# A change to a kernel

A Trainium2 kernel in raw Bass. Each change is traced through the code before it is run; then its result is given, and at the end why.

## The inputs

From the reference program:

~~~python
D_MODEL = 1024
BATCH = 1
SEQ = 256
DEPTH = 2
MEM_LEN = 256
POOL_WIDTH = D_MODEL // 2
POOL_GROUPS = 4
POOL_WINDOWS = (2, 4, 8, 16)
POOL_GROUP_IN = POOL_WIDTH // POOL_GROUPS
POOL_GROUP_OUT = D_MODEL // POOL_GROUPS
CONV_WIDTH = D_MODEL // 2
CONV_KERNEL = 31
IN_COLS = POOL_WIDTH + 2 * CONV_WIDTH + 2 * D_MODEL
N_XHEADS = 4
XHEAD_DIM = D_MODEL // N_XHEADS
D_FF = 2816
N_EXPERTS = 8
TOP_K = 2
N_DENSE = (DEPTH + 1) // 2
N_MOE = DEPTH // 2
EPS = 1e-6
kernel_name = "hybrid_pool_conformer_xattn_moe_trunk"
_drawn_inputs = setup_inputs
def setup_inputs(seed: int = 0) -> dict:
    key = jax.random.key(seed)
    ks = iter(jax.random.split(key, 32))
    f32 = jnp.float32
    def w(shape, fan_in):
        return jax.random.normal(next(ks), shape, f32) * (fan_in ** -0.5)
    def gain(shape):
        return 1.0 + 0.01 * jax.random.normal(next(ks), shape, f32)
    def bias(shape):
        return 0.01 * jax.random.normal(next(ks), shape, f32)
    return {
        "x": jax.random.normal(next(ks), (BATCH, SEQ, D_MODEL), f32),
        "mem": jax.random.normal(next(ks), (BATCH, MEM_LEN, D_MODEL), f32),
        "g_mix": gain((DEPTH, D_MODEL)),
        "w_in": w((DEPTH, D_MODEL, IN_COLS), D_MODEL),
        "w_pool": w((DEPTH, POOL_GROUPS, POOL_GROUP_IN, POOL_GROUP_OUT), POOL_GROUP_IN),
        "pool_scale": 1.0 + 0.02 * jax.random.normal(next(ks), (DEPTH, D_MODEL), f32),
        "w_dw": w((DEPTH, CONV_KERNEL, 1, CONV_WIDTH), CONV_KERNEL),
        "b_dw": bias((DEPTH, CONV_WIDTH)),
        "conv_ln_g": gain((DEPTH, CONV_WIDTH)),
        "conv_ln_b": bias((DEPTH, CONV_WIDTH)),
        "w_conv_out": w((DEPTH, CONV_WIDTH, D_MODEL), CONV_WIDTH),
        "w_mix_out": w((DEPTH, D_MODEL, D_MODEL), D_MODEL),
        "g_xattn": gain((DEPTH, D_MODEL)),
        "g_mem": gain((DEPTH, D_MODEL)),
        "w_xq": w((DEPTH, D_MODEL, D_MODEL), D_MODEL),
        "w_xkv": w((DEPTH, D_MODEL, 2 * D_MODEL), D_MODEL),
        "w_xo": w((DEPTH, D_MODEL, D_MODEL), D_MODEL),
        "g_ffn": gain((DEPTH, D_MODEL)),
        "w_ffn_gu": w((N_DENSE, D_MODEL, 2 * D_FF), D_MODEL),
        "w_ffn_down": w((N_DENSE, D_FF, D_MODEL), D_FF),
        "w_router": w((N_MOE, D_MODEL, N_EXPERTS), D_MODEL),
        "b_router": bias((N_MOE, N_EXPERTS)),
        "w_moe_gu": w((N_MOE, N_EXPERTS, D_MODEL, 2 * D_FF), D_MODEL),
        "w_moe_down": w((N_MOE, N_EXPERTS, D_FF, D_MODEL), D_FF),
        "g_final": gain((D_MODEL,)),
    }
def setup_inputs(seed=0):
    import zlib
    import numpy as np
    out = dict(_drawn_inputs(seed))
    spreads = {}
    factors = {'g_mix': 3.067,
     'conv_ln_g': 6.317,
     'conv_ln_b': 4.026,
     'g_xattn': 8.0,
     'g_mem': 8.0,
     'g_final': 185.002,
     'g_ffn': 8.0,
     'b_router': 64.0}
    for name, (base, spread) in spreads.items():
        noise = np.random.default_rng([zlib.crc32(name.encode()), seed]).standard_normal(out[name].shape)
        drawn = base * np.exp(spread * noise) if base else spread * noise
        out[name] = jnp.asarray(drawn.astype(out[name].dtype))
    for name, factor in factors.items():
        out[name] = (out[name] * factor).astype(out[name].dtype)
    return out
~~~

## The kernel

This version passes the check below. Parts that the changes do not touch are left out, as marked.

~~~python
import math
from contextlib import ExitStack
import concourse.bass as bass
from concourse import mybir
F32 = mybir.dt.float32
F32R = mybir.dt.float32r
I32 = mybir.dt.int32
ALU = mybir.AluOpType
ACT = mybir.ActivationFunctionType
X_AXIS = mybir.AxisListType.X
P = 128
EPS = 1e-6
UNIT = 2048
RING_A = 4
RING_M = 11
HL = 3
WARM = 7
WARM_UP = (11, 7)
HALF = P // 2
LIGHT = (1, 3, 5, 7)
# ... lines 21 to 30 stand in the diff
        self.of = {}
        self.before = {}
        self.last = [None] * 8
    def add(self, label, bank):
        self.used[bank] += 1
        assert label not in self.of, label
        self.of[label] = (bank, self.used[bank])
        self.before[label], self.last[bank] = self.last[bank], label
def stream_plan(depth, n_blocks):
    units = []
    for L in range(depth):
# ... lines 42 to 44 left out
        units += [("gate", L, j) for j in range(8)]
# ... lines 46 to 70 left out
def trunk(nc, x, mem, g_mix, w_in, w_pool, pool_scale, w_dw, b_dw, conv_ln_g, conv_ln_b, w_conv_out,
# ... lines 72 to 74 left out
    S = x.shape[1]
    KC = D // P
# ... lines 77 to 79 left out
    TAPS = w_dw.shape[1]
# ... lines 81 to 85 left out
    FF = w_ffn_down.shape[1]
# ... lines 87 to 93 left out
    index = {u: n for n, u in enumerate(units)}
# ... lines 95 to 113 left out
    for (kind, L, j) in units:
# ... lines 115 to 118 left out
        elif kind == "gate":
# ... lines 120 to 172 left out
            plan_norm("mix", 1)
            plan.add(("chunk1", 1), 1)
    plan.add(("logits",), 1)
# ... lines 176 to 199 stand in the diff
        def sem(name):
            return ctx.enter_context(nc.semaphore(name))
        bank = [ctx.enter_context(nc.psum_tensor(f"bank{b}", [P, 512], F32)) for b in range(8)]
# ... lines 203 to 213 left out
        _, qTh, _, kTl, vl, arena = share(
            [("below", [P, QKV], F32), ("qTh", [P, 8, S], F32R), ("between", [P, 8, S], F32), ("kTl", [P, 8, S], F32R),
             ("vl", [P, NT, D], F32R)],
            [("arena", [P, RING_M * UNIT], F32)])
        raw = [arena[:, s * UNIT:(s + 1) * UNIT] for s in range(RING_M)]
        at = RING_A * UNIT
        def carve(n):
            nonlocal at
            at += n
            assert at <= RING_M * UNIT
# ... lines 224 to 245 left out
        WH, _, gain_home, _, extra = share(
            [("WH", [P, HL, UNIT], F32R)],
            [("first", [P, D], F32), ("gain_home", [P, D], F32), ("middle", [P, UNIT], F32), ("extra", [P, UNIT], F32)])
# ... lines 249 to 251 left out
        MH, ML, hThm, hTlm, spare, hTf, xT = share(
            [("MH", [P, KC * S], F32R), ("ML", [P, KC * S], F32R)],
            [("hThm", [P, D], F32R), ("hTlm", [P, D], F32R), ("spare", [P, UNIT], F32)],
            [("hTf", [P, 2 * D], F32)],
            [("xT", [P, KC, S], F32)])
        SH, SL, ysb, sgm, yh, yl, upper_r, ones_r = share(
# ... lines 258 to 278 left out
        hotT_heavy, hotT_light = XL[:, 0:NT, P:2 * P], XL[:, NT:2 * NT, P:2 * P]
# ... lines 280 to 367 left out
        y_out, y_lo, turn_scattered, x_sum, loop_gated = (sem(n) for n in (
            "y_evicted", "y_low_evicted", "turn_scattered", "x_summed", "loop_gated"))
        hotT_turned, hotT_ready = sem("one_hot_turned"), sem("one_hot_turned_ready")
        nit_ready, PM_ready, PM0_ready, PT_ready, g_hi, g_lo, out_ready, stored = (
# ... lines 372 to 379 left out
            "light_hT_turned", "light_hT_ready"))
        part_landed = [sem(f"part_landed{s}") for s in range(RING_M)]
# ... lines 382 to 393 stand in the diff
        light_rows, PT_turned = sem("light_rows_turned"), sem("PT_turned")
        ROUTE_RANK, ROUTE_DIFF, ROUTE_COUNT, ROUTE_PICK, ROUTE_SORT = 9, 12, 13, 14, 24
# ... lines 396 to 400 left out
        def upto(turn, each, first):
            return turn * each + first
        def heavy(turn, each, first):
            if isinstance(turn, int) and turn <= LOOP_FROM:
                return (turn + 1) // 2 * each + first
            return turn * each + (first - LOOP_FROM // 2 * each)
        def mfull(label, turn):
            b, k = per.of[label]
            return bank_full[b], heavy(turn, per.used[b], base[b] + k)
        def bk(label):
            return bank[plan.of[label][0]]
        def mbk(label):
            return bank[per.of[label][0]]
        def last_result(kind, L, j):
            if kind in ("a", "b", "pin", "gate", "k", "q"):
# ... lines 416 to 428 left out
        for u in units:
            n_used += last_result(*u) is None
            used_at.append(n_used)
        used_base, n_used, moe_used = n_used, 0, []
        def moe_result(i):
            return {RING_M - 1: ("g", MP - 1), 2 * RING_M - 1: ("u", MP - 1), NM - 1: ("y", 1)}.get(i)
        for i in range(NM):
            n_used += moe_result(i) is None
# ... lines 437 to 441 left out
        def mthrough(i, turn):
            off, label = i // NM, moe_result(i % NM)
            if label:
                b, k = per.of[label]
                return bank_full[b], heavy(turn, per.used[b], off * per.used[b] + base[b] + k)
            return unit_used, heavy(turn, used_per, off * used_per + used_base + moe_used[i % NM])
        def light_through(stage, k, nth):
            last = k == (10 if stage == 2 else KC - 1)
            if last:
                return (light_y, nth + 1) if stage == 2 else (light_gu, nth * 2 * NS + stage * NS + NS)
            return light_used, nth * 24 + 7 * stage + k + 1
# ... lines 453 to 456 left out
        part = chunk_sums[:, 0:512].rearrange("p (c s) -> p c s", c=2)
# ... lines 458 to 496 left out
        def mread(label, back, turn):
            kind, *r = label
            s, n, k = {
# ... lines 500 to 503 left out
                "rowsT": lambda b: (g_lo, 2, 4 + b + 1),
            }[kind](*r)
            return s, (upto if kind in ("y", "rowsT") else heavy)(turn, n, k - n * back)
        def wsrc(kind, L, j):
            if kind in ("a", "b", "pin", "gate"):
                c0 = {"pin": 0, "a": CW, "b": 2 * CW, "gate": 3 * CW}[kind] + j * 256
# ... lines 510 to 527 left out
        def wdst(kind, slot):
            r = raw[slot]
            if kind in ("a", "b", "pin", "gate", "k", "q"):
# ... lines 531 to 540 left out
        def light_place(stage, c):
            if c < UNIT:
                return (spare, c) if stage == 0 else (arena, 10 * UNIT + c)
            if stage == 0:
                return arena, c - UNIT
            if c < 2 * UNIT:
                return extra, c - UNIT
            return (spare, c - 2 * UNIT) if c < 3 * UNIT else (arena, c - 3 * UNIT)
        def light_cols(stage, c, w):
            tile, at = light_place(stage, c)
            last_tile, last = light_place(stage, c + w - 1)
# ... lines 552 to 560 stand in the diff
                cuts = {0, w}
                for start in (r * FF + o, r * FF + FF // 2 + o):
                    for edge in ((UNIT,), (UNIT, 2 * UNIT, 3 * UNIT))[stage]:
# ... lines 564 to 574 left out
        def rows_T(b, turn):
            at = LIGHT_ROWS if isinstance(turn, int) and turn in LIGHT else ROWS_BANK
            return bank[at[b]][:, :].rearrange("p (c s) -> p c s", c=4)
        def scatter_groups(banks, by_tile=False):
            groups = [(m, t, banks[2 * m + t]) for m in range(2) for t in range(NT)]
            return sorted(groups, key=lambda g: g[1]) if by_tile else groups
# ... lines 581 to 584 left out
        def _(sp):
# ... lines 586 to 598 left out
            for n, (kind, L, j) in list(enumerate(units))[2:]:
# ... lines 600 to 613 left out
            def load_down(e, u):
                src = w_moe_down[0][bass.ds(e, 1), u * 256:u * 256 + 256].rearrange("o (p k) n -> (o p) (k n)", k=2)
                sp.dma_start(raw[u], src).then_inc(part_landed[DOWN_SEM[u]], 16)
# ... lines 617 to 620 left out
            def load_light_down(e, u):
                half = FF // 2
                if u == 10:
                    for k, landed in enumerate((part_landed[LIGHT_DOWN_SEM[u]], last_half)):
                        src = w_moe_down[0][bass.ds(e, 1), half * k + half - P:half * k + half]
# ... lines 626 to 628 left out
                f0 = u // 5 * half + u % 5 * 256
                src = w_moe_down[0][bass.ds(e, 1), f0:f0 + 256].rearrange("o (p k) n -> (o p) (k n)", k=2)
                sp.dma_start(light_unit(u), src).then_inc(part_landed[LIGHT_DOWN_SEM[u]], 16)
            def load_light_turn(e, turn, nth):
# ... lines 633 to 638 stand in the diff
                for r in range(1, KC):
                    heavy_down((r * FF + FF - UNIT - 1) // UNIT)
                    load_light_row(e, 0, r, 0, FF, part_landed[r])
                heavy_down(RING_M - 1)
                load_light_row(e, 1, 0, 0, UNIT, slot_landed)
                sp.wait_ge(*(mthrough(-HL, turn) if isinstance(turn, int) else (y_out, upto(turn, 2, 2))))
                load_light_row(e, 1, 0, UNIT, FF, extra_landed)
                load_light_row(e, 1, 1, 0, 2 * UNIT - FF, extra_landed)
                sp.wait_ge(*light_through(0, 0, nth))
                load_light_row(e, 1, 1, 2 * UNIT - FF, FF, part_landed[0])
                sp.wait_ge(*light_through(0, 1, nth))
                load_light_row(e, 1, 2, 0, 3 * UNIT - 2 * FF, part_landed[1])
                load_light_row(e, 1, 2, 3 * UNIT - 2 * FF, FF, part_landed[1])
                for r in range(3, KC):
# ... lines 653 to 659 stand in the diff
                        sp.sem_inc(part_landed[KC - 1], 16)
                    load_light_down(e, u)
            def load_first_row(e):
# ... lines 663 to 666 left out
            def row_end(r):
                return (r * FF + FF - 1) // UNIT
            def load_turn(e, turn, gate_rows=True):
# ... lines 670 to 677 stand in the diff
                        load_row(e, 0, r)
                    else:
                        load_first_row(e)
                for r in range(KC):
                    sp.wait_ge(lo_ready, heavy(turn, NM, NA + row_end(r) + 1))
                    load_row(e, 1, r)
                for u in range(RING_M):
                    sp.wait_ge(lo_ready, heavy(turn, NM, NA + RING_M + u + 1))
                    load_down(e, u)
            last_dense = {i: max(n for n in range(NA) if n % RING_A == i) for i in range(RING_A)}
            for r in (0, 3, 1, 2, 4, 5, 6, 7):
                if r < 3:
                    for i in range(r * FF // UNIT, min(RING_A - 1, row_end(r)) + 1):
# ... lines 691 to 699 left out
            for turn in range(1, LOOP_FROM):
                if turn in LIGHT:
                    load_light_turn(expert_at(turn + 1), turn, LIGHT.index(turn))
# ... lines 703 to 706 left out
            with sp.Fori(LOOP_FROM, n) as it:
                load_turn(sp.value_load(order[0:1, bass.ds(it - LOOP_FROM, 1)], min_val=0, max_val=NE - 1), it)
            load_light_turn(expert_at(NE), n, LIGHT.index(NE - 1))
# ... lines 710 to 720 left out
        for n, (kind, L, j) in enumerate(units):
# ... lines 722 to 725 left out
        def lights_before(turn):
            return turn // 2 if isinstance(turn, int) else LOOP_FROM // 2
        def row_in(stage, r, turn):
            return part_landed[r], upto(turn, 48, 16 * stage + 16 + light_extra(r, lights_before(turn)))
        def down_in(u, turn):
            s = DOWN_SEM[u]
            return part_landed[s], upto(turn, 48, 48 + light_extra(s, lights_before(turn))) if s < KC else upto(turn, 16, 16)
        def light_row_in(stage, r, turn, nth):
# ... lines 734 to 859 left out
        def _(act):
# ... lines 861 to 871 left out
            def squares(N, src, pieces, ready):
                for i, (m, t) in enumerate(pieces):
                    act.wait_ge(*ready(i, t))
                    ms = slice(m * 512, m * 512 + 512)
# ... lines 876 to 935 left out
            a.activation(WH[:, 0, 0:1024], raw[0][:, 0:1024], ACT.Copy).then_inc(hi_half, 1)
            act.wait_ge(vec_ready, 1)
            for b in range(4):
                mix_hi(0, b)
                if b == 1:
                    act.wait_ge(raw_landed[0], 16)
                    a.activation(WH[:, 0, 1024:2048], raw[0][:, 1024:2048], ACT.Copy).then_inc(hi_ready, 1)
            act.dma_start(wr[:, :, :], w_router[0].rearrange("(k p) e -> p k e", p=P)).then_inc(router_in, 16)
            hi(1)
            for n, (kind, L, j) in enumerate(units):
# ... lines 946 to 967 left out
                if kind == "gate":
                    act.wait_ge(*full(("gate", L, j)))
# ... lines 970 to 977 left out
                if (kind, L, j) in (("b", 0, 1), ("gu", 0, 5)):
                    ML = 0 if kind == "b" else 1
# ... lines 980 to 1126 left out
            def rows_hi(b, turn, rows_full, whole, half):
                act.wait_ge(*rows_full)
                if half and not whole:
                    rows = bank[ROWS_BANK[b]][:, 0:4 * HALF].rearrange("p (c s) -> p c s", c=4)
                    for m, done in enumerate((g_hi, g_lo)):
                        kk = 4 * b + 2 * m
                        a.activation(XF[:, kk:kk + 2, P:P + HALF], rows[:, 2 * m:2 * m + 2, :],
                                     ACT.Copy).then_inc(done, 1)
                elif half:
                    a.activation(XF[:, 4 * b:4 * b + 4, P:P + HALF], rows_T(b, turn)[:, :, 0:HALF], ACT.Copy)
                if whole:
                    a.activation(XH[:, 4 * b:4 * b + 4, 0:P], rows_T(b, turn), ACT.Copy).then_inc(g_hi, 1)
            def hotT_copy(turn, home, turned):
                act.wait_ge(hotT_turned, upto(turn, 1, 2))
                a.activation(home, turned.rearrange("p (t s) -> p t s", t=NT), ACT.Copy).then_inc(hotT_ready, 1)
            def light_scalar(turn, nth, last=False):
                act.wait_ge(turn_scattered, upto(turn, 4, 0))
                for j in range(NS):
                    act.wait_ge(light_gu, nth * 2 * NS + j + 1)
                    a.activation(light_sg(j), bank[LIGHT_G[j]][:, 0:SEGS[j][1]], ACT.Silu).then_inc(light_silu, 1)
                for j, (o, w) in enumerate(SEGS):
                    act.wait_ge(light_T, nth * NS + j + 1)
                    a.activation(hTf[:, o:o + w], bank[LIGHT_G[j]][:, 0:w], ACT.Copy).then_inc(light_hT, 1)
                if last:
                    act.wait_ge(PT_turned, 1)
                    a.activation(PT, bank[LIGHT_ROWS[0]][:, 0:S].rearrange("p (t s) -> p t s", t=NT),
                                 ACT.Copy).then_inc(PT_ready, 1)
                else:
                    hotT_copy(turn, hotT_heavy, bank[HOT_BANK][:, 0:S])
# ... lines 1156 to 1170 stand in the diff
                        act.wait_ge(*row_in(0, 0, turn))
                    act.wait_ge(*part_in(i, turn))
                    act.wait_ge(*mthrough(i - HL, turn))
                    a.activation(WH[:, (NA + i) % HL, :], raw[i % RING_M], ACT.Copy).then_inc(hi_ready, 1)
# ... lines 1175 to 1177 left out
                def hT_hi_m(j):
                    act.wait_ge(*mfull(("hT", j), turn))
                    if j >= 2:
                        act.wait_ge(*mthrough(2 * RING_M + 2 * j - 3, turn))
                    o = j % 2 * 512
                    a.activation(hThm[:, o:o + MWID[j]], mbk(("hT", j))[:, 0:MWID[j]], ACT.Copy).then_inc(hT_hi, 1)
                def rows_hi_m(b):
                    rows_hi(b, turn, mfull(("rowsT", b), turn), *next_rows)
                if not (isinstance(turn, int) and turn == 0):
# ... lines 1187 to 1189 left out
                for i in range(NM):
                    if i and i + 2 < NM:
                        hi_m(i + 2)
                    if i == 9:
                        if not (isinstance(turn, int) and turn == 0):
                            act.wait_ge(turn_scattered, upto(turn, 4, 0))
# ... lines 1196 to 1199 left out
                    if i in HT_AT:
                        hT_hi_m(HT_AT.index(i))
                    if i == FIRST_HOT_AT + 3 and isinstance(turn, int) and turn == 0:
                        act.wait_ge(hotT_turned, 1)
                        a.activation(hotT_heavy, bank[FIRST_HOT_BANK][:, 0:S].rearrange("p (t s) -> p t s", t=NT),
                                     ACT.Copy).then_inc(hotT_ready, 1)
                    if i in ROWS_AT:
                        rows_hi_m(ROWS_AT.index(i))
                        if i == ROWS_AT[0] and isinstance(turn, int):
                            hotT_copy(turn, hotT_light, bank[HALF_HOT_BANK][:, S:2 * S])
                for m in range(2):
                    act.wait_ge(*mfull(("y", m), turn))
                    a.activation(yh[:, m * 512:m * 512 + 512], bank[3 + m][:, :], ACT.Copy).then_inc(y_out, 1)
                if not isinstance(turn, int):
                    hotT_copy(turn, hotT_heavy, bank[LOOP_HOT_BANK][:, 0:S])
            for turn in range(LOOP_FROM):
                if turn in LIGHT:
                    light_scalar(turn, LIGHT.index(turn))
                else:
                    turn_scalar(turn, (turn + 1 not in LIGHT, turn + 1 in LIGHT))
            act.wait_ge(nit_ready, 1)
            n = act.value_load(n_it[0:1, 0:1], min_val=NE - 1, max_val=2 * NE - 1)
            with act.Fori(LOOP_FROM, n) as it:
                act.wait_ge(tab_ready, it - (LOOP_FROM - 1))
                a.activation(cnts[:, 3:4], cnts[:, 2:3], ACT.Silu).then_inc(tab_ready, 1)
                turn_scalar(it, (True, True))
            light_scalar(n, LIGHT.index(NE - 1), True)
# ... lines 1227 to 1232 left out
            ms = slice(0, 512)
# ... lines 1234 to 1237 left out
            act.dma_start(out[0].rearrange("(t p) d -> p t d", p=P)[:, 0, ms], xn[:, 0, ms]).then_inc(stored, 16)
        @block.vector
        def _(dve):
# ... lines 1241 to 1285 left out
            def conv_taps(L, count):
                for _ in range(count):
# ... lines 1288 to 1290 left out
                    half, i = divmod(i, 2 * TAPS)
                    k, c = divmod(i, 2)
                    c += 2 * half
                    if k == 0:
                        if c % 2 == 0:
                            dve.wait_ge(cu_ready, 2 * L + half + 1)
# ... lines 1297 to 1303 left out
            def sum_chunks(src, done_so_far):
                v.tensor_tensor(part, src[:, 0:2, :], src[:, 2:4, :], ALU.add).then_inc(csum, 1)
                dve.wait_ge(csum, done_so_far + 1)
                v.tensor_tensor(part[:, 0, :], part[:, 0, :], part[:, 1, :], ALU.add).then_inc(csum, 1)
# ... lines 1308 to 1342 left out
            def x_with_gain(m, t):
                dve.wait_ge(sq_done, 4 * norm_id("ffn", 1) + 2 * m + t + 1)
                ms = slice(m * 512, m * 512 + 512)
                v.tensor_tensor(xn[:, t, ms], xs[:, t, ms], gain_rows[:, ms], ALU.mult).then_inc(x_gained, 1)
# ... lines 1347 to 1374 left out
            for n, (kind, L, j) in enumerate(units):
# ... lines 1376 to 1405 left out
                if (kind, L, j) in (("pin", 0, 0), ("gu", 0, 5)):
                    ML = 0 if kind == "pin" else 1
# ... lines 1408 to 1626 left out
            def gather_lo(banks, want):
                for b in banks:
# ... lines 1629 to 1633 left out
                    ins.then_inc(g_lo, 1)
# ... lines 1635 to 1647 left out
            def sort_experts(part):
                if part == 0:
                    link(v.scalar_tensor_tensor(SLOT, FEW, -float(NE - 1), SLOT, ALU.mult, ALU.add))
                    link(v.tensor_scalar(CAP, FEW, -float(HALF), float(P), ALU.mult, ALU.add))
                if part == 1:
# ... lines 1653 to 1657 left out
                if part == 2:
# ... lines 1659 to 1662 left out
                if part == 3:
# ... lines 1664 to 1667 left out
            def rows_lo(b, turn, whole, half):
                if not whole:
                    return
# ... lines 1671 to 1678 stand in the diff
                                           ALU.add).then_inc(x_sum, 1)
            def result_lo(turn, m, count):
                dve.wait_ge(y_out, upto(turn, 2, 2 + m + count))
                ms = slice(m * 512, m * 512 + 512)
                v.tensor_tensor(yl[:, ms], bank[3 + m][:, :], yh[:, ms].bitcast(F32), ALU.subtract).then_inc(y_lo, count)
            def static_gate(turn):
                dve.wait_ge(dispatch, GATE_STEPS)
                return turn_gate[:, :, turn]
            def gate_in_loop(turn):
                def step(ins, k):
                    ins.then_inc(loop_gated, 1)
                    dve.wait_ge(loop_gated, upto(turn, 4, k))
                dve.wait_ge(turn_hot, upto(turn, HOT_STEPS, HOT_STEPS))
# ... lines 1692 to 1695 left out
            def one_hot(block, before, slots):
                if isinstance(block, int):
                    dve.wait_ge(dispatch, PLACE_STEPS)
                    v.tensor_scalar(turn_slot, place[:, :], float(1 - P * block), None, ALU.add).then_inc(turn_hot, 1)
                else:
                    v.tensor_scalar(turn_slot, turn_slot, float(-P), None, ALU.add).then_inc(turn_hot, 1)
                dve.wait_ge(turn_hot, before(1))
                line = iota[:, 0:slots].unsqueeze(1).to_broadcast([P, P // slots, slots])
                hot = PM[:, :, :].rearrange("p t (r s) -> p t r s", s=slots)
                for t in range(NT):
                    v.tensor_scalar(hot[:, t], line, turn_slot[:, t:t + 1], None, ALU.is_equal).then_inc(turn_hot, 1)
                dve.wait_ge(turn_hot, before(1 + NT))
                for t in range(NT):
                    v.scalar_tensor_tensor(hot[:, t], line, turn_slot[:, NT + t:NT + t + 1], hot[:, t], ALU.is_equal,
                                           ALU.add).then_inc(turn_hot, 1)
            def one_hot_next(turn, slots):
                dve.wait_ge(g_lo, upto(turn, 2, 4))
                dve.wait_ge(hotT_turned, upto(turn, 1, 1))
                one_hot(turn + 1, lambda k: upto(turn, HOT_STEPS, HOT_STEPS + k), slots)
            def light_vector(turn, nth, last=False):
                if last:
                    dve.wait_ge(dispatch, DISPATCH_STEPS)
                    dve.wait_ge(g_lo, upto(turn, 2, 4))
                    dve.wait_ge(hotT_turned, upto(turn, 1, 1))
                    for t in range(NT):
                        ins = v.tensor_scalar(PM[:, t, :].rearrange("p (r s) -> p r s", r=2),
                                              iota[:, 0:HALF].unsqueeze(1).to_broadcast([P, 2, HALF]),
                                              cur[:, 0, t:t + 1], cur[:, 1, t:t + 1], ALU.is_equal, ALU.mult)
                    ins.then_inc(PM_ready, 1)
                else:
                    one_hot_next(turn, P)
                    add_turn(turn - 1, scatter_groups(HEAVY_SCATTER), static_gate(turn - 1))
                for j, (o, w) in enumerate(SEGS):
                    dve.wait_ge(light_silu, nth * NS + j + 1)
                    dve.wait_ge(light_gu, nth * 2 * NS + NS + j + 1)
                    v.tensor_tensor(light_sg(j), light_sg(j), bank[LIGHT_U[j]][:, 0:w], ALU.mult).then_inc(light_h, 1)
# ... lines 1732 to 1739 stand in the diff
                    v.tensor_tensor(WL[:, (NA + i) % HL, :], raw[i % RING_M],
                                    WH[:, (NA + i) % HL, :].bitcast(F32), ALU.subtract).then_inc(lo_ready, 1)
                def hT_lo_m(j):
# ... lines 1743 to 1750 left out
                                    ).then_inc(h_ready, 1)
                if not (isinstance(turn, int) and turn == 0):
                    h0 = NA % HL
# ... lines 1754 to 1765 stand in the diff
                    if i and i + 2 < NM:
                        lo_m(i + 2)
                    if isinstance(turn, int) and turn == 0 and i < 4:
                        sort_experts(i)
                    if i == FIRST_HOT_AT and isinstance(turn, int) and turn == 0:
                        dve.wait_ge(g_lo, 4)
                        one_hot(0, lambda k: k, P)
                    if i == LOOP_GATE_AT and not isinstance(turn, int):
                        gate_in_loop(turn)
                    if i == HOT_AT:
                        one_hot_next(turn, HALF if isinstance(turn, int) else P)
                    if i in HT_AT and i > 21:
                        hT_lo_m(HT_AT.index(i))
# ... lines 1779 to 1781 left out
                    if i in ROWS_AT:
                        rows_lo(ROWS_AT.index(i), turn, *next_rows)
                for m in range(2):
                    result_lo(turn, m, 1)
                if not isinstance(turn, int):
                    add_turn(turn, scatter_groups(LOOP_SCATTER), loop_gate)
            for turn in range(LOOP_FROM):
                if turn in LIGHT:
                    light_vector(turn, LIGHT.index(turn))
                else:
                    turn_vector(turn, (turn + 1 not in LIGHT, turn + 1 in LIGHT))
            dve.wait_ge(nit_ready, 1)
            n = dve.value_load(n_it[0:1, 0:1], min_val=NE - 1, max_val=2 * NE - 1)
            dve.sem_inc(loop_gated, 4 * LOOP_FROM)
            with dve.Fori(LOOP_FROM, n) as it:
                turn_vector(it, (True, True))
            light_vector(n, LIGHT.index(NE - 1), True)
# ... lines 1799 to 1814 left out
            for r in range(1, 4):
                m, t = divmod(r, 2)
                ms = slice(m * 512, m * 512 + 512)
                total = x2 if r == 2 else bank[SC_BANK[r]][:, :]
                v.scalar_tensor_tensor(xn[:, t, ms].rearrange("p (c s) -> p c s", c=4),
# ... lines 1820 to 1822 left out
        def _(pe):
# ... lines 1824 to 2063 left out
            for n, (kind, L, j) in enumerate(units):
# ... lines 2065 to 2167 left out
                elif kind == "down":
# ... lines 2169 to 2181 left out
                    for t in range(NT):
# ... lines 2183 to 2186 left out
                        for m in range(2):
                            label = ("ffn", L, m, t)
                            ps = claim(label) if j == 0 else bk(label)
                            for k in range(2):
                                ts = slice(t * P, t * P + P)
                                ms = slice(m * 512, m * 512 + 512)
# ... lines 2193 to 2239 left out
            def claim_m(label, turn):
                prev = per.before[label]
                back = prev is None
                prev = prev or per.last[per.of[label][0]]
                if back and isinstance(turn, int) and turn == 0:
                    pe.wait_ge(*read(plan.last[per.of[label][0]]))
                else:
                    pe.wait_ge(*mread(prev, back, turn))
                return mbk(label)
            def done_m(ins, label):
                ins.then_inc(bank_full[per.of[label][0]], 1)
            def gather_rows(ps, b, chunks, turn, slots):
                pe.wait_ge(turn_hot, upto(turn, HOT_STEPS, 2 * HOT_STEPS))
                for c in chunks:
                    kk = 4 * b + c
                    for t in range(NT):
                        ins = te.matmul(ps[:, c * slots:c * slots + slots], xn[:, t, kk * P:kk * P + P],
                                        PM[:, t, 0:slots], start=(c, t) == (0, 0), stop=(c, t) == (3, NT - 1),
                                        skip_group_check=True)
                return ins
            def turn_one_hot(out):
# ... lines 2261 to 2277 stand in the diff
                    for r in range(2):
                        ins = te.matmul(outs[r * HALF:r * HALF + HALF], lefts, rights[r], start=start, stop=stop,
                                        skip_group_check=shared)
                    return ins
                pe.wait_ge(hotT_ready, upto(turn, 1, 1))
                for stage, banks in enumerate((LIGHT_G, LIGHT_U)):
                    if stage:
                        pe.wait_ge(x_sum, upto(turn, 4, 0))
                    for r in range(KC):
                        if stage == 0 and r in (0, 2):
                            pe.wait_ge(g_lo, upto(turn, 2, 3 + r // 2))
                        if r == 0:
                            pe.wait_ge(slot_landed if stage else spare_landed, 16 * nth + 16)
                        pe.wait_ge(*light_row_in(stage, r, turn, nth))
                        for j, a0, w in light_pieces(stage, r):
                            f, end = SEGS[j][0] + a0, a0 + w == SEGS[j][1]
                            ins = both(bank[banks[j]][:, a0:a0 + w], XF[:, r, P:P + HALF],
# ... lines 2295 to 2300 left out
                        if (stage, r) == (0, SCATTER_ROW) and not last:
                            scatter(turn - 1, scatter_groups(HEAVY_SCATTER), hotT_heavy)
                for j, (o, w) in enumerate(SEGS):
                    pe.wait_ge(light_h, nth * NS + j + 1)
# ... lines 2305 to 2309 left out
                pe.wait_ge(y_lo, upto(turn, 2, 2))
                for u in range(11):
                    if u in (0, 2, 4):
                        pe.wait_ge(light_hT, nth * NS + u // 2 + 1)
                    pe.wait_ge(*light_down_in(u, turn, nth))
                    w = light_unit(u)
                    for k in range(2):
                        if (u, k) == (10, 1):
                            pe.wait_ge(last_half, 16 * nth + 16)
                        o = (2 * (u % 5) + k) * P + u // 5 * HALF if u < 10 else 10 * P + k * HALF
                        ins = both(bank[3], hTf[:, o:o + HALF],
# ... lines 2321 to 2323 left out
                    if u == 1 and not last:
                        pe.wait_ge(turn_hot, HOT_STEPS * (turn + 2))
                        turn_one_hot(bank[HOT_BANK])
                    if u in NEXT_AT and not last:
                        half = NEXT_AT.index(u)
                        ins = gather_rows(bank[LIGHT_ROWS[0]], 0, range(2 * half, 2 * half + 2), turn, P)
                        if half:
                            ins.then_inc(light_rows, 1)
                    if u in (1, 3, 5, 7) and last:
# ... lines 2333 to 2337 left out
                    if u == 6 and last:
                        pe.wait_ge(PM_ready, 1)
                        for t in range(NT):
                            ins = te.transpose(bank[LIGHT_ROWS[0]][:, t * P:t * P + P], PM[:, t, :], ident[:, :])
# ... lines 2342 to 2348 stand in the diff
                    ps = claim_m(("hT", j), turn)
                    for c in range(MWID[j] // P):
# ... lines 2351 to 2361 stand in the diff
                    if halves:
                        pe.wait_ge(lo_half, heavy(turn, 1, 1))
                    else:
                        pe.wait_ge(lo_ready, heavy(turn, NM, NA + i + 1))
                    wh, wl = WH[:, (NA + i) % HL, :], WL[:, (NA + i) % HL, :]
                    if lap < 2:
                        kind = "gu"[lap]
                        for r, j, o, f, w in LAP[u]:
                            if halves and o == 1024:
                                pe.wait_ge(lo_ready, heavy(turn, NM, NA + 1))
                            if r == 0:
                                claim_m((kind, j), turn)
                            if lap == 0 and (j, f) == (0, 0) and (r % 2 == 0 if first else r in (0, 4)):
                                pe.wait_ge(g_lo, r // 2 + 1 if first else upto(turn, 2, 3 + r // 4))
                            ins = mm3(mbk((kind, j))[:, f:f + w], XH[:, r, 0:P], XL[:, r, 0:P], wh[:, o:o + w],
                                      wl[:, o:o + w], r == 0, r == KC - 1 and f + w == MWID[j])
                            if r == KC - 1 and f + w == MWID[j]:
                                done_m(ins, (kind, j))
                            if (kind, r, j, f + w) == ("u", KC - 1, MP - 2, 512):
# ... lines 2381 to 2386 stand in the diff
                            turn_one_hot(bank[FIRST_HOT_BANK])
                        continue
                    wh = wh.rearrange("p (k n) -> p k n", k=2)
                    wl = wl.rearrange("p (k n) -> p k n", k=2)
                    opens, final = u == 0, u == RING_M - 1
# ... lines 2392 to 2397 stand in the diff
                            ks = slice((u % 4 * 2 + k) * P, (u % 4 * 2 + k) * P + P)
                            ins = mm3(ps[:, :], hThm[:, ks], hTlm[:, ks], wh[:, k, ms], wl[:, k, ms],
                                      opens and k == 0, final and k == 1)
                        if final:
                            done_m(ins, ("y", m))
                    if not final:
# ... lines 2404 to 2416 stand in the diff
            turn_tensor(0, True)
            for turn in range(1, LOOP_FROM):
                if turn in LIGHT:
                    light_tensor(turn, LIGHT.index(turn))
# ... lines 2421 to 2424 left out
            with pe.Fori(LOOP_FROM, n) as it:
                turn_tensor(it)
            light_tensor(n, LIGHT.index(NE - 1), True)
            pe.wait_ge(PT_ready, 1)
            pe.wait_ge(y_out, upto(n, 2, 4))
            for r in (0, 2, 1, 3):
                m, t = divmod(r, 2)
                rows_at = slice(m * HALF, m * HALF + HALF)
                te.matmul(bank[SC_BANK[r]][:, :], PT[rows_at, t, :], ysb[rows_at, 0:512], start=r == 2, stop=True
# ... lines 2434 to 2451 left out
~~~

## The check

Each version is built for the chip and then run in the instruction-level simulator with its race detector on. The run must end, and the outputs must be finite and agree with the reference within bounds. A version can fail by a data race, a semaphore race, a deadlock, NaN or inf, wrong values, a read of memory that it has not written, or a refusal by the build. The simulator fills memory that was never written with NaN and refuses most reads of bytes that still belong to an earlier tile.

## Change 1, to the kernel above

~~~diff
--- before.py
+++ after.py
@@ -21,10 +21,10 @@
 LOOP_FROM = 6
 SEGS = ((0, 512), (512, 512), (1024, 384))
 TURN_T = {22: 1, 23: 2, 24: 3, 26: 4, 28: 5}
-TURN_ROWS = {27: 0, 29: 1}
+ROWS_AFTER, ROWS_LAST = 21, 27
 GATED_AT = (20, 21, 21, 22, 23, 24)
 HT_AT = (21, 22, 24, 26, 28, 30)
-ROWS_AT = (28, 30)
+ROWS_AT = (21, 28)
 class BankPlan:
     def __init__(self):
         self.used = [0] * 8
@@ -176,24 +176,25 @@
     plan.add(("rank",), 2)
     plan.add(("count",), 3)
     GATHER_BANK = (1, 6, 7, 4)
-    HEAVY_SCATTER, LIGHT_SCATTER, LOOP_SCATTER = (1, 6, 7, 4), (6, 7, 2, 3), (6, 7, 3, 4)
-    FIRST_HOT_BANK, HALF_HOT_BANK, HOT_BANK, LOOP_HOT_BANK = 3, 0, 0, 5
+    HEAVY_SCATTER, LIGHT_SCATTER, LOOP_SCATTER = (1, 6, 7, 4), (3, 3, 4, 4), (6, 7, 3, 4)
+    LAST_LIGHT_SCATTER = (3, 7, 4, 2)
+    FIRST_HOT_BANK, HALF_HOT_BANK, HOT_BANK, LOOP_HOT_BANK = 3, 4, 0, 5
     for b in range(4):
         plan.add(("gather", b), GATHER_BANK[b])
     base = list(plan.used)
     per = BankPlan()
     M_BANK = (0, 5, 2, 1, 6, 7)
-    ROWS_BANK = (0, 1)
+    ROWS_BANK = (4, 0)
     SC_BANK = (0, 5, 2, 6)
-    LIGHT_ROWS = (1, 4)
+    LIGHT_ROWS = (1, 6)
     LIGHT_G, LIGHT_U = M_BANK[0:NS], M_BANK[3:3 + NS]
     for kind in ("g", "u", "hT"):
         for j in range(MP):
             per.add((kind, j), M_BANK[j])
+    per.add(("rowsT", 0), ROWS_BANK[0])
     for m in range(2):
         per.add(("y", m), 3 + m)
-    for b in range(2):
-        per.add(("rowsT", b), ROWS_BANK[b])
+    per.add(("rowsT", 1), ROWS_BANK[1])
     with ExitStack() as ctx:
         def sb(name, shape, dt=F32):
             return ctx.enter_context(nc.sbuf_tensor(name, shape, dt))
@@ -382,12 +383,14 @@
         fin_sq_a, fin_sq_v, last_half = sem("final_squared_scalar"), sem("final_squared_vector"), sem("last_half_landed")
         spare_landed, slot_landed = sem("spare_landed"), sem("slot_landed")
         NEXT_AT = (3, 5)
-        SCATTER_ROW = 4
+        SCATTER_ROW, LATE_SCATTER = 4, 3
         HOT_STEPS = 1 + 2 * NT
         LOOP_GATE_AT, FIRST_HOT_AT, HOT_AT = 3, 10, 14
         extra_landed = sem("extra_landed")
         LIGHT_DOWN_SEM = (8, 9, 10, 7, 0, 1, 2, 3, 4, 5, 6)
-        LIGHT_DOWN_FREE = ((0, KC - 1), None, (1, 0), (1, 1), (1, 2), (1, 2), (1, 3), (1, 4), (1, 5), (1, 6), (1, 7))
+        LIGHT_DOWN_AT = (8, 9, 10, None, None, 4, 5, 6, 7, 8, None)
+        LIGHT_DOWN_FREE = ((0, KC - 1), None, (1, 0), (1, 1), (1, 2), (1, 5), (1, 6), (1, 7), None, (2, 0), (2, 4))
+        HEAVY_ROW_AFTER = (None, None, 5, 6, 7, 9, None, None)
         head_landed = sem("head_landed")
         DOWN_SEM = (0, 1, 2, 8, 3, 4, 5, 9, 6, 7, 10)
         turn_hot = sem("turn_one_hot")
@@ -552,9 +555,9 @@
             assert tile is last_tile and last == at + w - 1
             return tile[:, at:at + w]
         def light_unit(u):
-            if u in (3, 4):
-                return (extra, spare)[u - 3][:, :]
-            return raw[8 + u if u < 3 else u - 5]
+            if LIGHT_DOWN_AT[u] is None:
+                return (extra if u == 3 else spare)[:, :]
+            return raw[LIGHT_DOWN_AT[u]]
         def light_pieces(stage, r):
             pieces = []
             for j, (o, w) in enumerate(SEGS):
@@ -633,6 +636,8 @@
                 def heavy_down(u):
                     floor = 0 if isinstance(turn, int) else LOOP_FROM // 2 * NM
                     sp.wait_ge(lo_ready, heavy(turn, NM, max(NA - RING_M + u + 1, floor)))
+                if nth:
+                    sp.wait_ge(*light_through(2, RING_M - 1, nth - 1))
                 load_light_row(e, 0, 0, 0, UNIT, spare_landed)
                 heavy_down(0)
                 load_light_row(e, 0, 0, UNIT, FF, part_landed[0])
@@ -653,7 +658,7 @@
                     sp.wait_ge(*light_through(0, r - 1, nth))
                     load_light_row(e, 1, r, 0, FF, part_landed[r - 1])
                 for u in range(RING_M):
-                    if u != 1:
+                    if LIGHT_DOWN_FREE[u]:
                         stage, r = LIGHT_DOWN_FREE[u]
                         sp.wait_ge(*light_through(stage, r, nth))
                     if u == 0:
@@ -670,8 +675,9 @@
                 for r in range(KC):
                     if not gate_rows:
                         continue
-                    sp.wait_ge(*light_through(2, min(row_end(r) + 5, RING_M - 1), LIGHT.index(
-                        (turn if isinstance(turn, int) else LOOP_FROM) - 1)))
+                    if HEAVY_ROW_AFTER[r] is not None:
+                        sp.wait_ge(*light_through(2, HEAVY_ROW_AFTER[r], LIGHT.index(
+                            (turn if isinstance(turn, int) else LOOP_FROM) - 1)))
                     if not isinstance(turn, int):
                         sp.wait_ge(lo_ready, heavy(turn, NM, max(NA - RING_M + row_end(r) + 1, LOOP_FROM // 2 * NM)))
                     if r:
@@ -1156,15 +1162,19 @@
                     rows_hi(0, turn, (light_rows, 2 * nth + 1), True, False)
                 act.wait_ge(light_y, nth + 1)
                 a.activation((ysb if last else yh)[:, 0:512], bank[3][:, :], ACT.Copy).then_inc(y_out, 2)
-                if last:
-                    return
-                rows_hi(1, turn, (light_rows, 2 * nth + 2), True, False)
+                if not last and turn == LOOP_FROM - 1:
+                    light_rows_hi(turn)
+            def light_rows_hi(turn):
+                rows_hi(1, turn, (light_rows, 2 * LIGHT.index(turn) + 2), True, False)
             def turn_scalar(turn, next_rows):
                 def first_hi():
                     h0 = NA % HL
                     act.wait_ge(head_landed, heavy(turn, 16, 0))
                     act.wait_ge(*mthrough(-HL, turn))
+                    act.wait_ge(*light_through(2, 3, LIGHT.index((turn if isinstance(turn, int) else LOOP_FROM) - 1)))
                     a.activation(WH[:, h0, 0:1024], raw[0][:, 0:1024], ACT.Copy).then_inc(hi_half, 1)
+                    if isinstance(turn, int):
+                        light_rows_hi(turn - 1)
                     a.activation(WH[:, h0, 1024:UNIT], raw[0][:, 1024:UNIT], ACT.Copy).then_inc(hi_ready, 1)
                 def hi_m(i):
                     if i == 1:
@@ -1671,8 +1681,9 @@
                 dve.wait_ge(g_hi, upto(turn, 2, 4 + b + 1))
                 v.tensor_tensor(XL[:, 4 * b:4 * b + 4, 0:P], rows_T(b, turn),
                                 XH[:, 4 * b:4 * b + 4, 0:P].bitcast(F32), ALU.subtract).then_inc(g_lo, 1)
-            def add_turn(turn, groups, gate):
-                for i, (m, t, b) in enumerate(groups):
+            def add_turn(turn, groups, gate, part=range(4)):
+                for i in part:
+                    m, t, b = groups[i]
                     dve.wait_ge(turn_scattered, upto(turn, 4, i + 1))
                     ms = slice(m * 512, m * 512 + 512)
                     v.scalar_tensor_tensor(xs[:, t, ms], bank[b][:, :], gate[:, t:t + 1], xs[:, t, ms], ALU.mult,
@@ -1732,8 +1743,9 @@
                 if not last:
                     rows_lo(0, turn, True, False)
                     result_lo(turn, 0, 2)
-                    rows_lo(1, turn, True, False)
-                    add_turn(turn, scatter_groups(LIGHT_SCATTER, True), static_gate(turn))
+                    if turn == LOOP_FROM - 1:
+                        rows_lo(1, turn, True, False)
+                        add_turn(turn, scatter_groups(LAST_LIGHT_SCATTER, True), static_gate(turn))
             def turn_vector(turn, next_rows):
                 def lo_m(i):
                     dve.wait_ge(hi_ready, heavy(turn, NM, NA + i + 1))
@@ -1754,12 +1766,18 @@
                     dve.wait_ge(hi_half, heavy(turn, 1, 1))
                     v.tensor_tensor(WL[:, h0, 0:1024], raw[0][:, 0:1024], WH[:, h0, 0:1024].bitcast(F32), ALU.subtract
                                     ).then_inc(lo_half, 1)
+                    if isinstance(turn, int):
+                        rows_lo(1, turn - 1, True, False)
                     dve.wait_ge(hi_ready, heavy(turn, NM, NA + 1))
                     v.tensor_tensor(WL[:, h0, 1024:UNIT], raw[0][:, 1024:UNIT], WH[:, h0, 1024:UNIT].bitcast(F32),
                                     ALU.subtract).then_inc(lo_ready, 1)
                     for i in range(1, HL):
                         lo_m(i)
+                        if i == 1 and isinstance(turn, int):
+                            add_turn(turn - 1, scatter_groups(LIGHT_SCATTER, True), static_gate(turn - 1), range(2))
                 for i in range(NM):
+                    if i == LATE_SCATTER + 2 and isinstance(turn, int) and turn:
+                        add_turn(turn - 1, scatter_groups(LIGHT_SCATTER, True), static_gate(turn - 1), range(2, 4))
                     if i == 21:
                         gated(1)
                         hT_lo_m(0)
@@ -2261,17 +2279,17 @@
                 for t in range(NT):
                     ins = te.transpose(out[:, t * P:t * P + P], PM[:, t, :], ident[:, :])
                 ins.then_inc(hotT_turned, 1)
-            def scatter(turn, groups, hotT, halves=False):
+            def scatter(turn, groups, hotT, halves=False, part=range(0, 4, 2)):
                 pe.wait_ge(hotT_ready, upto(turn, 1, 1))
                 pe.wait_ge(y_lo, upto(turn, 2, 4))
-                for i in range(0, 4, 2):
-                    for part in (yh, yl):
+                for i in part:
+                    for half in (yh, yl):
                         for m, t, b in groups[i:i + 2]:
                             rows_at = slice(m * HALF, m * HALF + HALF) if halves else slice(0, P)
                             ms = slice(0, 512) if halves else slice(m * 512, m * 512 + 512)
-                            ins = te.matmul(bank[b][:, :], hotT[rows_at, t, :], part[rows_at, ms], start=part is yh,
-                                            stop=part is yl)
-                            if part is yl:
+                            ins = te.matmul(bank[b][:, :], hotT[rows_at, t, :], half[rows_at, ms], start=half is yh,
+                                            stop=half is yl)
+                            if half is yl:
                                 ins.then_inc(turn_scattered, 1)
             def light_tensor(turn, nth, last=False):
                 def both(outs, lefts, rights, start, stop, shared=False):
@@ -2342,7 +2360,10 @@
                         ins.then_inc(PT_turned, 1)
                 if not last:
                     gather_rows(bank[LIGHT_ROWS[1]], 1, range(4), turn, P).then_inc(light_rows, 1)
-                    scatter(turn, scatter_groups(LIGHT_SCATTER, True), hotT_light, True)
+                    if turn == LOOP_FROM - 1:
+                        scatter(turn, scatter_groups(LAST_LIGHT_SCATTER, True), hotT_light, True)
+                    else:
+                        scatter(turn, scatter_groups(LIGHT_SCATTER, True), hotT_light, True, (0,))
             def turn_tensor(turn, first=False):
                 def hT_m(j):
                     pe.wait_ge(h_ready, heavy(turn, MP, 2 * NB + j + 1))
@@ -2351,11 +2372,24 @@
                         f = c // 2 * 2 * P
                         ins = te.transpose(ps[:, c * P:c * P + P], heavy_sg(j)[:, f + c % 2:f + 2 * P:2], ident[:, :])
                     done_m(ins, ("hT", j))
+                def rows_of_next(b):
+                    ps = claim_m(("rowsT", b), turn)
+                    if b == 0 and isinstance(turn, int):
+                        pe.wait_ge(turn_hot, HOT_STEPS * (turn + 2))
+                        turn_one_hot(ps[:, S:2 * S])
+                    done_m(gather_rows(ps, b, range(4), turn, HALF if isinstance(turn, int) else P), ("rowsT", b))
                 if not first:
                     pe.wait_ge(hotT_ready, upto(turn, 1, 1))
-                    pe.wait_ge(x_sum, upto(turn, 4, 0))
+                    if not isinstance(turn, int):
+                        pe.wait_ge(x_sum, upto(turn, 4, 0))
                 for i in range(NM):
                     lap, u = divmod(i, RING_M)
+                    if i == 1 and not first:
+                        pe.wait_ge(g_lo, upto(turn, 2, 4))
+                    if i == ROWS_AFTER + 1:
+                        if not first:
+                            pe.wait_ge(x_sum, upto(turn, 4, 0))
+                        rows_of_next(0)
                     if lap == 2 and u % 2 == 0:
                         pe.wait_ge(hT_lo, heavy(turn, MP, NB + 1 + u // 2 + 1))
                     halves = i == 0 and not first
@@ -2381,6 +2415,9 @@
                                 hT_m(0)
                         if u < RING_M - 1:
                             ins.then_inc(unit_used, 1)
+                        if i == LATE_SCATTER and isinstance(turn, int) and turn:
+                            pe.wait_ge(x_sum, 4 * turn - 2)
+                            scatter(turn - 1, scatter_groups(LIGHT_SCATTER, True), hotT_light, True, (2,))
                         if first and i == FIRST_HOT_AT + 2:
                             pe.wait_ge(route, ROUTE_COUNT)
                             pe.wait_ge(turn_hot, HOT_STEPS)
@@ -2392,6 +2429,8 @@
                     if opens and first:
                         pe.wait_ge(hotT_ready, 1)
                     for m in range(2):
+                        if opens and m and isinstance(turn, int):
+                            pe.wait_ge(hotT_ready, turn + 2)
                         ps = claim_m(("y", m), turn) if opens else bank[3 + m]
                         ms = slice(m * 512, m * 512 + 512)
                         for k in range(2):
@@ -2404,13 +2443,8 @@
                         ins.then_inc(unit_used, 1)
                     if i in TURN_T:
                         hT_m(TURN_T[i])
-                    if i in TURN_ROWS:
-                        b = TURN_ROWS[i]
-                        ps = claim_m(("rowsT", b), turn)
-                        if b == 0 and isinstance(turn, int):
-                            pe.wait_ge(turn_hot, HOT_STEPS * (turn + 2))
-                            turn_one_hot(ps[:, S:2 * S])
-                        done_m(gather_rows(ps, b, range(4), turn, HALF if isinstance(turn, int) else P), ("rowsT", b))
+                    if i == ROWS_LAST:
+                        rows_of_next(1)
                 if not isinstance(turn, int):
                     scatter(turn, scatter_groups(LOOP_SCATTER), hotT_heavy)
                     turn_one_hot(bank[LOOP_HOT_BANK])
~~~

### Trace

1. Hunks in order.
- ROWS_AFTER/ROWS_LAST replace TURN_ROWS; ROWS_AT becomes (21, 28).
- LIGHT_SCATTER becomes (3,3,4,4), LAST_LIGHT_SCATTER (3,7,4,2), HALF_HOT_BANK 4, ROWS_BANK (4,0), LIGHT_ROWS (1,6); `rowsT` 0 is planned before `y`.
- LATE_SCATTER, LIGHT_DOWN_AT, a new LIGHT_DOWN_FREE and HEAVY_ROW_AFTER; `light_unit` uses the table.
- SP gains an `if nth:` wait and conditional waits before heavy rows.
- ACT moves `rows_hi(1)` of a light turn into the next heavy turn and gains a `light_through(2, 3, ...)` wait.
- DVE moves `rows_lo(1)` and splits `add_turn`.
- PE splits `scatter`, moves the rows, and moves or adds waits on x_sum, g_lo and hotT_ready.

2. Bank 4 in a heavy turn. Could rowsT 0 overwrite scatter data still being read? `scatter_groups((3,3,4,4), True)` gives (0,0,3),(1,0,4),(0,1,3),(1,1,4). The first pair runs at the end of the light turn, after y_lo 2·turn+4, which covers bank 3. Bank 4's heavy scatter was read before stage 1's `x_sum, upto(turn, 4, 0)`. The second pair waits `x_sum, 4 * turn - 2`: at turn 2 that is 6, i.e. 4 from turn 0 and 2 from turn 1. Before rowsT 0, i = 22 waits x_sum 4·turn, supplied by DVE at i = 5. Both reuses are ordered.

3. Bank 4 from rowsT 0 to y 1. The one-hot sits in columns 256:512 and the gather in 0:256. `claim_m(("y", 1))` has prev rowsT 0, so g_lo 2·turn+5, and `hotT_ready, turn + 2` covers the one-hot copy. ACT issues both at i = 21 and they need only PE work ahead of y 1. There is no cycle. In the loop, DVE's `rows_lo(0)` at 21 supplies g_lo.

4. XH overwritten at ACT's i = 21 in the loop: it waits for rowsT 0's bank_full, and PE issues that gather after unit 21. The Trainium skill's TensorE page says MATMULs complete in program order, so laps 0 and 1 have finished with XH.

5. Bank 0 now holds rowsT 1, and a light turn writes bank 0 at r = 0 having waited only g_lo 2·turn+3, which is rows 0. Is ACT still reading bank 0? ACT reads rowsT 1 at i = 28, then issues hi_m(31) at i = 29; DVE lo_m(31) waits for that and PE unit 31 waits for lo_ready. ACT is strict FIFO, so the read precedes the light turn. In the loop, DVE's `rows_lo(1)` at 28 also precedes its lo_m(31). Ordered, through a longer chain.

6. Banks 1 and 6 after a light turn. Heavy unit 0 covers columns 0..2047, j = 0..3, banks 0, 5, 2, 1; g 0's claim waits rowsT 1 back, g_lo 2·turn+4. Bank 6 is g 4 at unit 1, after the new `if i == 1` wait at 2·turn+4. DVE `rows_lo(1, turn - 1)` supplies it without PE's heavy work. After turn 5, scatter banks 3, 4, 7, 2 are read before the loop's first x_sum wait.

7. Light down units in memory. Stage 1 sits in the arena at c − 6144: row 5 is 7936..10752, row 6 10752..13568, row 7 13568..16384. u5 in raw[4] (8192..10240) waits (1,5); u6 in raw[5] waits (1,6); u7 in raw[6] waits (1,7), and u8 in raw[7] follows it on SP. u9 reuses raw[8] after (2,0), u10 reuses spare after (2,4). The next light turn's spare load waits `light_through(2, RING_M - 1, nth - 1)`. The two-part u10 destination lines are left out. No overlap shows.

8. Heavy rows in memory. Row 0 is 0..2816 and row 1 2816..5632: raw[0] to raw[2], which hold no down unit now, and SP has waited past (1,4). Row 2 (to 8448) touches raw[4], waits u5. Row 3 waits u6, row 4 waits u7, row 5 (14080..16896) touches raw[6] to raw[8], waits u9. Rows 6 and 7 need u9, u1, u2. `extra` under WH slot 2 is covered by ACT's `light_through(2, 3, ...)`. Bytes are safe.

9. Semaphores of those same DMAs. Question: can a heavy row's increments meet a wait meant for a light down unit? `LIGHT_DOWN_SEM = (8, 9, 10, 7, 0, 1, 2, 3, 4, 5, 6)` gives u4 part_landed[0], u5 part_landed[1], u6 [2], u7 [3], u8 [4], u9 [5], u10 [6]. Heavy row r is awaited on `part_landed[r]` in `row_in`, so row r shares its counter with light unit r+4.
- The old wait was `min(row_end(r) + 5, RING_M - 1)`: row 1 waited u7, row 2 u9, row 3 onward u10. Each is at or past unit r+4, so the earlier increments had been consumed.
- Now row 0 shares with u4, and SP waited (2,4) for u10: consumed, safe.
- Row 1 shares with u5. HEAVY_ROW_AFTER[1] is None. SP's last printed wait is (2,4), the completion of u4's matmuls. PE's `light_down_in(5, ...)` comes after that. Row 1's DMA can be issued while u5's is in flight and PE is still waiting on part_landed[1].
- Row 2 shares with u6 but waits only u5; row 3 with u7 waits u6; row 4 with u8 waits u7; row 6 with u10 waits only u9. Row 5 with u9 waits u9 and is safe.

10. Does queue order rescue row 1? Both come from SP. The Trainium skill's DMA page says completion is not FIFO per issuing engine, and that two DMAs in flight on one semaphore let the later one's early engine completions fill the earlier one's count. So PE's wait for u5 can be met by a mix of u5's and row 1's increments with part of u5 not landed. The bodies of `load_row`, `load_first_row` and `light_down_in` are left out; the named tables fix their semaphores, and no printed wait separates the pair. This arises at the first light-to-heavy crossing, turn 1 to turn 2.

11. Deadlock from the late scatter: PE at i = 3 needs x_sum from DVE between lo_m(1) and lo_m(2), whose scatters PE issued in the light turn. DVE's second pair at i = 5 follows lo_m(6), which needs hi_m(6) and unit 3's `unit_used`, incremented before the scatter. It runs.

12. Weighing: banks, bytes and wait cycles close on the printed lines. What stays open is the lost guard on part_landed[1], [2], [3], [4] and [6]. The moved waits follow the new memory layout and not the semaphore sharing. The likely first failure is a semaphore race at part_landed[1], between u5's load and heavy row 1; possible wrong data from an early read of u5 ranks behind it. A detector that treats one SP queue as ordered, or an unseen wait, would let the version pass.

Verdict before the run: it fails with a semaphore race (chance of passing: 27 in 100).

### Result

The version failed with a semaphore race.

~~~text
SemaphoreRace: SP (I-571) increments semaphore 234:part_landed1 from 112 to 128 and is not ordered after PE (I-11238)'s wait for it >= 112, which can be met by SP (I-513) (incremented it to 112) and also by this update: on hardware the wait may pass after either.
~~~

## Trying a fix

Step 9 found it: PE (I-11238)'s wait for 112 is u5's, counted by SP (I-513); heavy row 1 is SP (I-571), 112 to 128. `HEAVY_ROW_AFTER[1]` is None. Rows 2, 3, 4, 6 repeat the slip; each row r must wait for unit r+4.

~~~diff
--- before.py
+++ after.py
@@ -391,5 +391,5 @@
         LIGHT_DOWN_AT = (8, 9, 10, None, None, 4, 5, 6, 7, 8, None)
         LIGHT_DOWN_FREE = ((0, KC - 1), None, (1, 0), (1, 1), (1, 2), (1, 5), (1, 6), (1, 7), None, (2, 0), (2, 4))
-        HEAVY_ROW_AFTER = (None, None, 5, 6, 7, 9, None, None)
+        HEAVY_ROW_AFTER = (None, 5, 6, 7, 8, 9, 10, None)
         head_landed = sem("head_landed")
         DOWN_SEM = (0, 1, 2, 8, 3, 4, 5, 9, 6, 7, 10)
~~~

`light_through` fires only after PE has passed the wait for the unit named, so rows 1 to 6 now increment after the wait that shares their counter; row 0 already follows u4, row 7 follows u3. Every wait is the same or later, so the byte guards stay, and no light unit needs a heavy row, so no cycle appears. The risk is a second fault hidden in the moved scatters, rows or bank reuse, which the trace found ordered. Chance of passing: 82 in 100.

The patched version passed the check.

The pass, in the simulator only (no chip ran it), confirms a cure: the shared counters are ordered, and nothing is only quieted. Row 1 is what the failing run reached; the entries for rows 2, 3, 4 and 6 were not tested alone. Only a part of the earlier issue is given up: rows 1 to 4, 6 and 7 are issued later than in change 1, but rows 0 to 5 still wait for an earlier light down unit than before the change. The try's naming of u5's wait and of heavy row 1 rested on the left-out bodies of `light_down_in` and `load_row`.

## Why change 1 failed

The deciding rule for two DMAs on one semaphore: an increment that a wait did not count is safe only if ordered after that wait or after the increments it counted. The Trainium skill's DMA page adds that a later DMA's early engine completions can fill an earlier one's count. Before the change, `min(row_end(r) + 5, RING_M - 1)` supplied the order. A chip could start u5's matmul on data not fully landed (not run).

The trace in hindsight. The forecast was right. Step 9 decided it, by pairing row r with unit r+4 and finding row 1 unguarded; step 10 ruled out queue order as a rescue. Step 9's general pairing holds for rows 0 to 6 only: by `LIGHT_DOWN_SEM` row 7 shares `part_landed[7]` with u3, which SP's wait for (2,4) already covers.

Step 10 rested on the left-out bodies of `load_row` and `light_down_in`; the message's counts fit the pair. The doubt in step 12 about a detector that orders one SP queue is settled for the increments of these two DMAs: it does not order them. Step 9's further gaps at rows 2, 3, 4 and 6 were not reached by the failing run; the patched version closes them with waits for u6, u7, u8 and u10.

The patched version also supports the closures of banks, memory and cycles in steps 2 to 7 and 11, in the simulator. It does not test step 8's claim for the shorter waits, because its rows 1 to 4 and 6 wait longer.

To carry over. When a change moves DMA destinations and relaxes the waits before reuse to match the new addresses, check also which semaphore each DMA increments. The increments of a later DMA on the same semaphore must be ordered after the wait for the earlier one, or after the increments which that wait counted; issue order on one queue gives neither.
